# A change to a kernel

A Trainium2 kernel in raw Bass. Each change is traced through the code before it is run; then its result is given, and at the end why.

## The inputs

From the reference program:

~~~python
D_MODEL = 1024
BATCH = 1
SEQ = 256
DEPTH = 2
PLE_DIM = 256
FOX_HEADS = 8
FOX_HEAD_DIM = 64
FOX_WIDTH = FOX_HEADS * FOX_HEAD_DIM
Q_BLOCK = 128
POOL_WINDOWS = (2, 4, 8, 16)
POOL_GROUPS = 4
POOL_GROUP_DIM = 128
POOL_WIDTH = POOL_GROUPS * POOL_GROUP_DIM
GDN_HEADS = 4
GDN_HEAD_DIM = 128
GDN_WIDTH = GDN_HEADS * GDN_HEAD_DIM
GDN_CONV = 4
GDN_CHUNK = 64
N_BRANCHES = 3
IN_SPLITS = (3 * FOX_WIDTH, FOX_HEADS, POOL_WIDTH, 3 * GDN_WIDTH, GDN_HEADS, GDN_HEADS, GDN_WIDTH, N_BRANCHES * D_MODEL)
IN_WIDTH = sum(IN_SPLITS)
PEER_HEADS = 8
PEER_KEYS = 128
PEER_N_EXPERTS = PEER_KEYS * PEER_KEYS
PEER_QUERY_DIM = 256
PEER_HALF = PEER_QUERY_DIM // 2
PEER_TOPK = 16
PEER_TOKEN_BLOCK = 128
DEEPNORM_ALPHA = (2 * DEPTH) ** 0.25
DEEPNORM_BETA = (8 * DEPTH) ** -0.25
LN_EPS = 1e-5
RMS_EPS = 1e-6
L2_EPS = 1e-6
kernel_name = "hybrid_fox_pool_gdn_peer_deepnorm"
_drawn_inputs = setup_inputs
def setup_inputs(seed: int = 0) -> dict:
    key = jax.random.key(seed)
    ks = jax.random.split(key, 26)
    f32 = jnp.float32
    nrm = lambda k, shape, s: jax.random.normal(k, shape, f32) * s
    dt = jnp.exp(jax.random.uniform(ks[9], (DEPTH, GDN_HEADS), f32, math.log(1e-3), math.log(1e-1)))
    return {
        "x": nrm(ks[0], (BATCH, SEQ, D_MODEL), 1.0),
        "p": nrm(ks[1], (DEPTH, BATCH, SEQ, PLE_DIM), 1.0),
        "w_in": nrm(ks[2], (DEPTH, D_MODEL, IN_WIDTH), D_MODEL ** -0.5),
        "fox_fb": 3.0 + nrm(ks[3], (DEPTH, FOX_HEADS), 0.5),
        "pool_w": nrm(ks[4], (DEPTH, POOL_GROUPS, POOL_GROUP_DIM, POOL_GROUP_DIM), POOL_GROUP_DIM ** -0.5),
        "pool_scale": 1.0 + nrm(ks[5], (DEPTH, POOL_WIDTH), 0.1),
        "gdn_conv": nrm(ks[6], (DEPTH, GDN_CONV, 1, 3 * GDN_WIDTH), GDN_CONV ** -0.5),
        "gdn_a_log": jnp.log(jax.random.uniform(ks[7], (DEPTH, GDN_HEADS), f32, 1.0, 16.0)),
        "gdn_dt_bias": dt + jnp.log(-jnp.expm1(-dt)),
        "gdn_norm": 1.0 + nrm(ks[8], (DEPTH, GDN_HEAD_DIM), 0.05),
        "w_branch": nrm(ks[10], (DEPTH, N_BRANCHES, FOX_WIDTH, D_MODEL), FOX_WIDTH ** -0.5),
        "w_out": nrm(ks[11], (DEPTH, D_MODEL, D_MODEL), D_MODEL ** -0.5 * DEEPNORM_BETA),
        "ln1_g": 1.0 + nrm(ks[12], (DEPTH, D_MODEL), 0.05),
        "ln1_b": nrm(ks[13], (DEPTH, D_MODEL), 0.02),
        "peer_wq": nrm(ks[14], (DEPTH, D_MODEL, PEER_HEADS * PEER_QUERY_DIM), D_MODEL ** -0.5),
        "peer_k1": nrm(ks[15], (DEPTH, PEER_HEADS, PEER_KEYS, PEER_HALF), PEER_HALF ** -0.5),
        "peer_k2": nrm(ks[16], (DEPTH, PEER_HEADS, PEER_KEYS, PEER_HALF), PEER_HALF ** -0.5),
        "peer_u": nrm(ks[17], (DEPTH, PEER_N_EXPERTS, D_MODEL), D_MODEL ** -0.5),
        "peer_v": nrm(ks[18], (DEPTH, PEER_N_EXPERTS, D_MODEL), DEEPNORM_BETA),
        "ple_gate": nrm(ks[19], (DEPTH, D_MODEL, D_MODEL), D_MODEL ** -0.5),
        "ple_proj": nrm(ks[20], (DEPTH, PLE_DIM, D_MODEL), PLE_DIM ** -0.5 * DEEPNORM_BETA),
        "ln2_g": 1.0 + nrm(ks[21], (DEPTH, D_MODEL), 0.05),
        "ln2_b": nrm(ks[22], (DEPTH, D_MODEL), 0.02),
    }
def setup_inputs(seed=0):
    import zlib
    import numpy as np
    out = dict(_drawn_inputs(seed))
    spreads = {}
    factors = {}
    for name, (base, spread) in spreads.items():
        noise = np.random.default_rng([zlib.crc32(name.encode()), seed]).standard_normal(out[name].shape)
        drawn = base * np.exp(spread * noise) if base else spread * noise
        out[name] = __import__('jax').numpy.asarray(drawn.astype(out[name].dtype))
    for name, factor in factors.items():
        out[name] = (out[name] * factor).astype(out[name].dtype)
    return out
~~~

## The kernel

This version passes the check below. Parts that the changes do not touch are left out, as marked.

~~~python
import itertools
from contextlib import ExitStack
import numpy as np
import concourse.bass as bass
from concourse import mybir
F32 = mybir.dt.float32
F32R = mybir.dt.float32r
U32 = mybir.dt.uint32
ALU = mybir.AluOpType
ACT = mybir.ActivationFunctionType
AX_X = mybir.AxisListType.X
P = 128
D = 1024
KT = D // P
T = 256
NB = T // P
DEPTH = 2
PLE = 256
FH, FD = 8, 64
GH, GD = 4, 128
# ... lines 21 to 24 left out
EH, KEYS, TOPK = 8, 128, 16
NE = KEYS * KEYS
# ... lines 27 to 30 left out
CAND_RUNS = ((0, 1, 16), (1, 1, 8), (2, 1, 5), (3, 1, 4), (4, 1, 3), (5, 3, 2), (8, 8, 1))
NCAND = sum(n * w for _, n, w in CAND_RUNS)
# ... lines 33 to 38 left out
C_BAND = C_LEV + LEVELS * CHUNK
C_IOTA = C_BAND + 3 * 4 * P
C_SIGN = C_IOTA + 64
NCONST = C_SIGN + 16
# ... lines 43 to 45 left out
Q_PW = Q_WS + KT * 16
Q_PT = Q_PW + 512
NPARAM = Q_PT + 2 * T
# ... lines 49 to 55 stand in the diff
    s += [("smallT",), ("pool", 0), ("pool", 1), ("small", 0), ("small", 1), ("softplus",)]
    s += [("gdn", 0, 0), ("gdn", 0, 1), ("cum", 0), ("cum", 1), ("cumT",)]
# ... lines 58 to 74 left out
    def br(n):
        return [[("br", n, c, b) for b in range(2)] for c in range(2)]
    chain = []
    for lev in range(1, LEVELS):
        chain.append([("y", lev, c) for c in range(2)])
        chain.append([(k, lev, c) for k in (("ty", "uy") if lev < LEVELS - 1 else ("uy",)) for c in range(2)])
# ... lines 81 to 88 left out
    for i in range(max(len(chain), len(fill))):
        s += chain[i] if i < len(chain) else []
        s += fill[i] if i < len(fill) else []
# ... lines 92 to 115 stand in the diff
def group_list():
    g = []
    for kind in ("pool", "gdn0", "gdn1", "gdn2", "z", "fq", "fk", "fv"):
        if kind in ("fq", "fk"):
            g.append(([(kind, 0), (kind, 1)], True, [None, (kind, 0), None, (kind, 1)]))
        elif kind[:3] == "gdn":
            st = [("gdn", int(kind[3]), p) for p in range(2)]
# ... lines 123 to 125 left out
    for kind, n in (("gate", 0), ("gate", 1), ("br", 0), ("br", 1), ("gate", 2), ("br", 2)):
        if kind == "gate":
            g += [([(kind, n, c, 0), (kind, n, c, 1)], True, [None, None, None, (kind, n, c, 1)]) for c in range(2)]
# ... lines 129 to 142 stand in the diff
PIECES = [(i, j) for i, g in enumerate(GROUPS) for j in range(len(g[2]))]
# ... lines 144 to 150 stand in the diff
        late = st[len(st) // 2] if lo else st[0]
        for j, step in enumerate((st[0], st[0], late, late)):
            at.setdefault(step, []).append((b, j))
    return at
def put_splits(at, step, places):
    for j, at_step in enumerate(places):
# ... lines 157 to 182 stand in the diff
        def sb(name, cols, dt=F32):
            return ctx.enter_context(nc.sbuf_tensor(name, [P, cols], dt))
        def sem(name):
            return ctx.enter_context(nc.semaphore(name))
        cst = sb("cst", NCONST)
# ... lines 188 to 199 left out
        hT = hidden_r.rearrange("p (i k t) -> p i k t", i=2, k=KT)
# ... lines 201 to 219 left out
        lt, att, Um = (at(7168 + 1024 * i, 512).rearrange("p (b n) -> p b n", b=2) for i in range(3))
# ... lines 221 to 232 left out
        DT = at(20492, 512).rearrange("p (b n) -> p b n", b=2)
        osq = at(20492, 512)
# ... lines 235 to 240 stand in the diff
        scs = scs_flat.rearrange("p (b l n) -> p b l n", b=2, l=16)
        sl = at(14336, 256).rearrange("p (s n) -> p s n", s=2)
        tv = at(14592, 32).rearrange("p (s k) -> p s k", s=2)
        tif = at(14624, 32).rearrange("p (s k) -> p s k", s=2)
        cand, candi = at(14656, NCAND), at(14720, NCAND)
        top, posf, idxf, texp = (at(14784 + 16 * i, 16) for i in range(4))
        eq = at(14848, TOPK * NCAND).rearrange("p (k c) -> p k c", k=TOPK)
# ... lines 248 to 250 left out
        posu = sb("posu", TOPK, U32)
        idxu = sb("idxu", NB * RANKS, U32)
# ... lines 253 to 271 left out
        psum = ctx.enter_context(nc.psum_tensor("psum", [P, NBANK, 512], F32))
# ... lines 273 to 278 left out
        after = cst[:, C_AFTER:C_AFTER + P]
# ... lines 280 to 289 left out
        def over(ap, n):
            return ap.unsqueeze(2).broadcast_to([ap.shape[0], ap.shape[1], n])
        def each(ap, n):
            return ap.unsqueeze(1).broadcast_to([ap.shape[0], n, ap.shape[1]])
        ident_in, consts_in, consts_back, out_sent = sem("ident_in"), sem("consts_in"), sem("consts_back"), sem("out_sent")
        x_in = [sem(f"x_in{b}") for b in range(NB)]
        params_in, ln_in = sem("params_in"), sem("ln_in")
        piece_in = [sem(f"piece_in{i}") for i in range(RAWS)]
        piece_used, w_hi_ready = sem("piece_used"), sem("w_hi_ready")
        w_lo_ready, pool_lo_ready = sem("w_lo_ready"), sem("pool_lo_ready")
        act_hi_ready, small_hi_ready, small_lo_ready = (sem(n) for n in ("act_hi_ready", "small_hi_ready", "small_lo_ready"))
        bank_filled = [sem(f"bank_filled{i}") for i in range(NBANK)]
        bank_drained = [sem(f"bank_drained{i}") for i in range(NBANK)]
        dve_step, act_step = sem("dve_step"), sem("act_step")
        sp_neg, sp_exp, sp_one, sp_ln, logs_ready = (sem(n) for n in ("sp_neg", "sp_exp", "sp_one", "sp_ln", "logs_ready"))
        ecum_ready, dt_ready, conv_ready, silu_ready = (sem(n) for n in ("ecum_ready", "dt_ready", "conv_ready", "silu_ready"))
        sq_ready, ss_ready, rs_ready = (sem(n) for n in ("sq_ready", "ss_ready", "rs_ready"))
        u_init, x1_ready, x_ready = (sem(n) for n in ("u_init", "x1_ready", "x_ready"))
        fmax_ready, fexp_ready = sem("fmax_ready"), sem("fexp_ready")
# ... lines 309 to 315 stand in the diff
        dot_ready, dot_used, diag_ready, row_used = (sem(n) for n in ("dot_ready", "dot_used", "diag_ready", "row_used"))
        acc_filled, acc_drained, base_ready = sem("acc_filled"), sem("acc_drained"), sem("base_ready")
# ... lines 318 to 322 left out
        def filled(L, step):
            b, use = place(L, step)
            return bank_filled[b], use + 1
        def drained(L, step):
            b, use = place(L, step)
            return bank_drained[b], use + 1
# ... lines 329 to 344 left out
        def lo_ready(L, piece):
            if piece in POOL_LO:
                return pool_lo_ready, L * len(POOL_LO) + POOL_LO.index(piece) + 1
            return w_lo_ready, L * len(DVE_LO) + DVE_LO.index(piece) + 1
        def split_at(L, step):
# ... lines 350 to 361 stand in the diff
                return [brT[:, 0, i, 2 * step[1]:2 * step[1] + 2, :] for i in range(2)]
            b = step[1]
            return [brT[:, 1 if kind == "foT" else 0, i, :, b * P:(b + 1) * P] for i in range(2)]
        block = ctx.enter_context(nc.Block())
        @block.sync
        def _(sp):
            sp.dma_start(cst[:, C_ID:C_ID + P], consts[:, C_ID:C_ID + P]).then_inc(ident_in, 16)
# ... lines 369 to 383 left out
        def _(pool):
# ... lines 385 to 387 left out
            for L in range(DEPTH):
                for step in STEPS:
# ... lines 390 to 398 left out
                    if step == ("at", 1):
                        pool.wait_ge(cum_out, 16 * (L + 1))
                        pool.wait_ge(*filled(L, ("t4", 3, 1)))
# ... lines 402 to 404 left out
                        pool.dma_start(ckeys, every.broadcast_to([P, FH, T])).then_inc(ckeys_in, 16)
                        pool.wait_ge(cdiag_in, 16 * (L + 1))
                        nc.gpsimd.tensor_tensor(cdiag, cdiag, each(cmask, FH), ALU.add).then_inc(cmask_added, 1)
                        pool.wait_ge(ckeys_in, 16 * (L + 1))
                        nc.gpsimd.tensor_tensor(ckeys[:, :, P:T], ckeys[:, :, P:T], each(cmask, FH), ALU.add).then_inc(cmask_added, 1)
                    if kind == "y" and step[2] and step[1] < LEVELS - 1:
                        pool.wait_ge(*dense_consts(L))
                        for c in range(2):
# ... lines 413 to 420 stand in the diff
                    if step == ("select", 0):
                        pool.wait_ge(h1_ready, NB * (L + 1))
                        pool.dma_start(lnr[:, :], lnrows[L, 1]).then_inc(ln_in, 16)
# ... lines 424 to 432 stand in the diff
                        if n == RANKS - 1 and L + 1 < DEPTH:
                            pool.wait_ge(*filled(L, ("pp", 1, 1)))
                            pool.dma_start(par[:, :], params[L + 1]).then_inc(params_in, 16)
                    if kind == "experts":
                        b = step[1]
                        n0 = (L * NB + b) * RANKS
                        with pool.Fori(0, EH) as r:
# ... lines 440 to 447 stand in the diff
                                    pool.wait_ge(idx_staged, r * 2 + (L * 2 * EH + i // RING + 1))
                                    pool.nop(nofuse=True)
                                nc.gpsimd.indirect_dma_start(
                                    slots[i % RING][:, :], None, experts[:, :],
                                    bass.IndirectOffsetOnAxis(stage[:, i:i + 1], 0)).then_inc(slot_in[i % RING], 16)
                    if kind == "ln2" and step[1] == 1 and L + 1 < DEPTH:
                        pool.wait_ge(acc_filled, NB * (L + 1))
                        pool.dma_start(cst[:, C_DMASK:C_DMASK + 2 * D], consts[:, C_DMASK:C_DMASK + 2 * D]).then_inc(consts_back, 16)
                        pool.wait_ge(h2_ready, NB * (L + 1))
                        pool.dma_start(lnr[:, :], lnrows[L + 1, 0]).then_inc(ln_in, 16)
        @block.tensor
        def _(pe):
            mm, tp = nc.tensor.matmul, nc.tensor.transpose
            pe.wait_ge(ident_in, 16)
            def split(L, g, j):
                n = split_number(L, (g, j))
                pe.wait_ge(*lo_ready(L, (g, j)))
                return w_hi[:, n % HIS, :], w_lo[:, raw_slot(L, (g, j)), :]
            def whole(L, g, j):
                pe.wait_ge(*loaded(L, (g, j)))
                return raw[:, raw_slot(L, (g, j)), :]
            def read(L, g, j, last):
                if GROUPS[g][2][j] is None:
                    last.then_inc(piece_used, 1)
            def mm3(dst, left, right, start, stop):
                mm(dst, left[0], right[0], start=start, stop=False)
                mm(dst, left[0], right[1], start=False, stop=False)
                return mm(dst, left[1], right[0], start=False, stop=stop)
            def token_major(L, g, pieces, src, blocks, kt, uses):
                for j in pieces:
                    w = split(L, g, j)
                    for ps, b in blocks:
                        for i in range(2):
                            k = 2 * (j - pieces[0]) + i
                            last = mm3(ps, [src[:, i2, k, b * P:(b + 1) * P] for i2 in range(2)], [x[:, i * 512:(i + 1) * 512] for x in w], k == 0, k == kt - 1)
                        if j == pieces[-1]:
                            ends[b] = last
# ... lines 485 to 497 stand in the diff
                for k in range(KT):
                    last = mm3(ps[:, i * T:(i + 1) * T], [x[:, k * P:(k + 1) * P] for x in w], [hT[:, i2, k, :] for i2 in range(2)], k == 0, k == KT - 1)
                read(L, g, j, last)
                return last
# ... lines 502 to 512 left out
            for L in range(DEPTH):
                for step in STEPS:
# ... lines 515 to 531 left out
                    if kind == "experts":
# ... lines 533 to 538 left out
                        def weigh(r, i, ends):
                            pe.wait_ge(diag_ready, r * TOPK + (n0 + i + 2))
# ... lines 541 to 549 left out
                        pe.wait_ge(acc_filled, L * NB + b + 1)
                        pe.sem_inc(row_used, 1)
                        continue
# ... lines 553 to 559 stand in the diff
                        blocks = []
                        for b in range(2):
                            bk, use = place(L, ("pg", c, b))
                            if j == 0:
                                pe.wait_ge(bank_drained[bk], use)
                            blocks.append((psum[:, bk, :], b))
                        gate_piece(L, c, j, blocks)
                        if j == 3:
                            for b in range(2):
                                ends[b].then_inc(bank_filled[place(L, ("pg", c, b))[0]], 1)
# ... lines 570 to 572 left out
                    bk, use = place(L, step)
# ... lines 574 to 600 left out
                    elif kind == "smallT":
                        pe.wait_ge(small_lo_ready, L + 1)
                        for b in range(2):
                            for q in range(2):
                                pe.wait_ge(*drained(L, ("hT", b, q)))
# ... lines 606 to 611 left out
                    elif kind in ("pool", "z", "fv", "gate"):
                        token_major(L, g, range(4), hT, blocks, KT, True)
                    elif kind == "wq0":
                        for q in range(2):
# ... lines 616 to 622 stand in the diff
                        b = step[1]
                        pe.wait_ge(logs_ready, L + 1)
# ... lines 625 to 801 left out
        def _(act):
            AC = nc.scalar.activation
            links = [0]
            def link(ins, r=None):
                links[0] += 1
                ins.then_inc(act_step, 1)
                act.wait_ge(act_step, links[0] if r is None else r * ROW_LINKS + links[0])
                if r is not None:
                    act.nop(nofuse=True)
# ... lines 811 to 822 left out
            act.sem_inc(dot_used, TOPK)
            for L in range(DEPTH):
                for step in STEPS:
# ... lines 826 to 828 left out
                    if step == ("hT", 0, 0):
                        act.wait_ge(params_in, 16 * (L + 1))
                        AC(w_small[:, 0, :], par[:, Q_WS:Q_WS + KT * 16], ACT.Copy).then_inc(small_hi_ready, 1)
                    if L == 0 and step == ("smallT",):
                        for piece in first_group(0):
                            split_hi(*piece)
                    if step == ("ln2", 0):
                        for piece in first_group(L + 1):
# ... lines 837 to 842 stand in the diff
                        act.wait_ge(sp_neg, L + 1)
                        AC(spe, spz, ACT.Exp).then_inc(sp_exp, 1)
# ... lines 845 to 861 left out
                    if kind == "texp":
                        act.wait_ge(top_ready, L * 2 * EH + step[1] + 1)
                        AC(texp, texp, ACT.Exp).then_inc(texp_ready, 1)
                        continue
                    if kind == "row":
                        _, r, i = step
                        n = r * TOPK + i
                        n0, g0 = L * NB * RANKS, L * NB * EH
                        if i == 0:
                            act.wait_ge(wts_ready, g0 + r + 1)
                        act.wait_ge(dot_ready, n0 + n + 1)
                        AC(gel[:, i:i + 1], dots[:, i:i + 1], ACT.Gelu).then_inc(dot_used, 1)
                        act.wait_ge(dot_used, n0 + n + 1 + TOPK)
# ... lines 875 to 882 stand in the diff
                        n0 = (L * NB + step[1]) * RANKS
                        g0 = (L * NB + step[1]) * EH
                        b = step[1]
                        def head(r, beside, looped=True):
                            act.wait_ge(wts_ready, r + (g0 + 1))
                            act.nop(nofuse=True)
                            AC(wst[:, :], wts[:, bass.ds(r * TOPK + b * RANKS, TOPK)], ACT.Copy).then_inc(wts_staged, 1)
                            act.wait_ge(wts_staged, r + (L * EH + 1))
                            act.nop(nofuse=True)
                            for i in range(TOPK):
                                act.wait_ge(dot_ready, r * TOPK + (n0 + i + 1))
# ... lines 894 to 901 left out
                                if i == 12 and beside == "select":
                                    act.wait_ge(top_ready, r + (g0 + AHEAD + 1))
                                    act.nop(nofuse=True)
                                    AC(texp, texp, ACT.Exp).then_inc(texp_ready, 1)
# ... lines 906 to 913 left out
                        head(EH - 2, "norm", False)
                        head(EH - 1, None, False)
                        continue
# ... lines 917 to 923 stand in the diff
                        act.wait_ge(*drained(L, step))
                        AC(ecum[:, b, :], cpos[:, b, :], ACT.Exp).then_inc(ecum_ready, 1)
                        continue
# ... lines 927 to 1005 left out
                    elif kind == "pt":
                        _, b, hp = step
                        w = 2 * (b + 1) * P
                        last = AC(fP[:, hp % 2, 0:w], ps[:, 0:w], ACT.Copy)
                    elif kind == "gate":
                        _, n, c, b = step
# ... lines 1012 to 1017 stand in the diff
                    elif kind == "wq":
                        k = 2 * step[2]
                        last = AC(qpT[:, k:k + 2, :], ps.rearrange("p (k t) -> p k t", k=2), ACT.Copy)
# ... lines 1021 to 1029 left out
                    last.then_inc(done, 1)
# ... lines 1031 to 1035 left out
        def _(dve):
            TT, TS, STT, CP = nc.vector.tensor_tensor, nc.vector.tensor_scalar, nc.vector.scalar_tensor_tensor, nc.vector.tensor_copy
            links = [0]
            def link(ins, r=None):
                links[0] += 1
                ins.then_inc(dve_step, 1)
# ... lines 1042 to 1047 stand in the diff
                    last = nc.vector.max(tv[:, s, 0:8], sl[:, s, :])
                link(last, r)
# ... lines 1050 to 1069 left out
                for a, n, w in CAND_RUNS:
                    for dst, src in ((cand, tv), (candi, tif)):
                        o_ = dst[:, col:col + n * w].rearrange("p (n w) -> p n w", n=n)
                        last = TT(o_, over(src[:, 0, a:a + n], w), each(src[:, 1, 0:w], n), ALU.add)
                    col += n * w
# ... lines 1075 to 1097 stand in the diff
                link(nc.vector.tensor_reduce(tsum[:, :], texp, AX_X, ALU.add), r)
                link(nc.vector.reciprocal(trec[:, :], tsum[:, :]), r)
                TS(wts[:, bass.ds(g * TOPK, TOPK)], texp, trec[:, 0:1], None, ALU.mult).then_inc(wts_ready, 1)
            def statistics(src):
# ... lines 1102 to 1105 left out
                TS(mv[:, 1:2], mv[:, 1:2], LN_EPS, None, ALU.add).then_inc(var_ready, 1)
                yield
            def norm(src, r, b, n, ready):
# ... lines 1109 to 1111 left out
                STT(h[:, b, :], r, rstd[:, 0:1], lnr[:, D:2 * D], ALU.mult, ALU.add).then_inc(ready, 1)
# ... lines 1113 to 1116 left out
            def split_lo(L, piece):
                n, s = split_number(L, piece), raw_slot(L, piece)
                dve.wait_ge(w_hi_ready, n + 1)
                TT(w_lo[:, s, :], raw[:, s, :], w_hi[:, n % HIS, :].bitcast(F32), ALU.subtract).then_inc(w_lo_ready, 1)
            dve.sem_inc(diag_ready, 1)
            for L in range(DEPTH):
# ... lines 1123 to 1129 stand in the diff
                    if kind == "softplus":
                        dve.wait_ge(*drained(L, ("small", 1)))
                        dve.wait_ge(consts_in, 16)
                        link(TT(spy, sm[:, :, 0:12], each(cst[:, C_SIGN:C_SIGN + 12], 2), ALU.mult))
                        STT(spz, spy, -1.0, spy, ALU.mult, ALU.min).then_inc(sp_neg, 1)
# ... lines 1135 to 1137 left out
                        TS(spu, spe, 1.0, None, ALU.add).then_inc(sp_one, 1)
# ... lines 1139 to 1188 left out
                    if kind == "select":
                        dve.wait_ge(*drained(L, ("sc", 0, step[1])))
# ... lines 1191 to 1194 left out
                        continue
                    if kind == "row":
# ... lines 1197 to 1214 stand in the diff
                        continue
                    if kind == "experts":
                        b = step[1]
                        n0 = (L * NB + b) * RANKS
                        def head(r, beside, looped):
                            choose = iter(())
                            if beside == "select":
                                choose = select_head(L, r + (b * EH + AHEAD), r if looped else None)
                            elif beside == "norm":
                                choose = itertools.chain(statistics(base[:, 0, :]), norm(base[:, 0, :], base[:, 0, :], 0, L * 4 + 3, h2_ready))
                            for i in range(TOPK):
                                dve.wait_ge(dot_used, r * TOPK + (n0 + i + 1))
                                dve.wait_ge(slot_in[i % RING], r * 32 + (n0 // RING + i // RING + 1) * 16)
# ... lines 1228 to 1244 left out
                    bk, use = place(L, step)
                    done = bank_drained[bk]
# ... lines 1247 to 1260 left out
                    if step in HI_STEPS:
# ... lines 1262 to 1267 left out
                        elif kind == "oT":
                            last = STT(lo, ps.rearrange("p (k t) -> p k t", k=4), par[:, Q_NORM:Q_NORM + 1], hi.bitcast(F32), ALU.mult, ALU.subtract)
# ... lines 1270 to 1275 stand in the diff
                    elif kind == "cum":
                        b = step[1]
                        dve.wait_ge(*filled(L, step))
                        TS(cneg[:, b, :], ps[:, 0:12], -1.0, None, ALU.mult)
                        CP(cpos[:, b, :], ps[:, 8:16]).then_inc(done, 1)
                    elif kind == "gbc":
                        b = step[1]
                        dve.wait_ge(*drained(L, ("cum", b)))
                        dve.wait_ge(*filled(L, step))
# ... lines 1285 to 1420 left out
        for kind, (rb, tb) in enumerate(((0, 0), (0, 1), (1, 1))):
# ... lines 1422 to 1431 left out
def kernel(x, p, w_in, fox_fb, pool_w, pool_scale, gdn_conv, gdn_a_log, gdn_dt_bias, gdn_norm, w_branch, w_out,
# ... lines 1433 to 1451 left out
    for L in range(DEPTH):
        def put(step, w, by_tile=False):
# ... lines 1454 to 1458 left out
        for step, start in zip((("pool", 0), ("gdn", 0, 0), ("gdn", 1, 0), ("gdn", 2, 0), ("z", 0), ("fq", 0), ("fk", 0), ("fv", 0)), columns):
# ... lines 1460 to 1468 left out
        for hd in range(EH):
# ... lines 1470 to 1472 left out
        for hd in range(EH):
# ... lines 1474 to 1481 left out
        small = np.concatenate([w_in[L][:, o_f:o_f + FH], w_in[L][:, o_a:o_a + GH], w_in[L][:, o_b:o_b + GH]], 1)
# ... lines 1483 to 1487 left out
    experts = np.concatenate([peer_u.reshape(DEPTH * NE, D), peer_v.reshape(DEPTH * NE, D)], 1)
# ... lines 1489 to 1497 left out
~~~

## The check

Each version is built for the chip and then run in the instruction-level simulator with its race detector on. The run must end, and the outputs must be finite and agree with the reference within bounds. A version can fail by a data race, a semaphore race, a deadlock, NaN or inf, wrong values, a read of memory that it has not written, or a refusal by the build. The simulator fills memory that was never written with NaN and refuses most reads of bytes that still belong to an earlier tile.

## Change 1, to the kernel above

~~~diff
--- before.py
+++ after.py
@@ -49,7 +49,9 @@
 RING = 8
 RANKS = EH * TOPK
 AHEAD = 2
-SELECT_LINKS = 20
+SELECT_LINKS = 24
+RAW_HEADS = 3
+HALF = TOPK // 2
 ROW_LINKS = TOPK
 def steps():
     s = [("hT", b, q) for b in range(2) for q in range(2)]
@@ -92,24 +94,25 @@
     s += tail
     s += sum(br(2), [])
     s += [("mT", b, q) for b in range(2) for q in range(2)]
-    s += [("out", 0, 0), ("out", 0, 1), ("out", 1, 0), ("stats", 0), ("ln1", 0), ("out", 1, 1), ("stats", 1)]
-    s += [("pp", 0, 0), ("h1T", 0, 0), ("h1T", 0, 1), ("ln1", 1), ("pp", 1, 0), ("wq0", 0), ("h1T", 1, 0), ("h1T", 1, 1)]
-    s += [("sc", 0, 0), ("pp", 0, 1), ("wq0", 1), ("sc", 1, 0), ("pp", 1, 1), ("select", 0)]
-    s += [("wqh", 0, 1), ("wq", 0, 1), ("sc", 0, 1), ("sc", 1, 1), ("texp", 0), ("select", 1)]
-    s += [("wqh", 1, 0), ("wq", 1, 0), ("sc", 0, 2), ("sc", 1, 2), ("texp", 1)]
-    s += [("pgw", 0, j) for j in range(4)]
-    beside = {(hd - 3, 3): [("wqh", hd // 2, hd % 2)] for hd in range(3, EH)}
-    beside |= {(hd - 3, 6): [("wq", hd // 2, hd % 2)] for hd in range(3, EH)}
-    beside |= {(hd - 3, 9): [("sc", 0, hd), ("sc", 1, hd)] for hd in range(3, EH)}
-    beside[0, 5] = [("pg", 0, 0), ("pg", 0, 1)]
-    beside |= {(5, 3 + 3 * j): [("pgw", 1, j)] for j in range(4)}
-    beside[5, 12] += [("pg", 1, 0), ("pg", 1, 1)]
+    s += [("out", 0, 0), ("out", 0, 1), ("out", 1, 0), ("stats", 0), ("ln1", 0), ("out", 1, 1)]
+    s += [("h1T", 0, 0), ("h1T", 0, 1), ("h1hi", 0), ("stats", 1), ("ln1", 1), ("wq0", 0), ("sc", 0, 0)]
+    s += [("h1T", 1, 0), ("h1T", 1, 1), ("select", 0), ("h1hi", 1), ("wq0", 1), ("sc", 1, 0), ("texp", 0)]
+    s += [("wqh", 0, 1), ("wq", 0, 1), ("sc", 0, 1), ("sc", 1, 1)]
+    s += [("wqh", 1, 0), ("wq", 1, 0), ("sc", 0, 2), ("sc", 1, 2)]
+    beside = {(0, 9): [("wqh", 1, 1)], (0, 12): [("wq", 1, 1)], (0, 14): [("sc", 0, 3), ("sc", 1, 3)]}
+    beside |= {(hd - 3, 3): [("wqh", hd // 2, hd % 2)] for hd in range(4, EH)}
+    beside |= {(hd - 3, 6): [("wq", hd // 2, hd % 2)] for hd in range(4, EH)}
+    beside |= {(hd - 3, 9): [("sc", 0, hd), ("sc", 1, hd)] for hd in range(4, EH)}
+    beside |= {(5, 1): [("pp", 0, 0), ("pp", 1, 0)], (5, 4): [("pp", 0, 1), ("pp", 1, 1)]}
+    beside |= {at: [("pgw", 0, j)] for j, at in enumerate(((5, 7), (5, 10), (5, 13), (6, 0)))}
+    beside |= {at: [("pgw", 1, j)] for j, at in enumerate(((6, 4), (6, 7), (6, 10), (6, 13)))}
+    beside |= {(6 + c, 2 - c): [("pg", c, 0), ("pg", c, 1)] for c in range(2)}
     for r in range(EH):
         for i in range(TOPK):
             s += [("row", r, i)] + beside.get((r, i), [])
     s += [("ln2", 0), ("experts", 1), ("ln2", 1)]
     return s
-NO_BANK = {"softplus", "onorm", "stats", "ln1", "ln2", "select", "texp", "wqh", "pgw", "row", "experts"}
+NO_BANK = {"softplus", "onorm", "stats", "ln1", "ln2", "select", "texp", "h1hi", "wqh", "pgw", "row", "experts"}
 STEPS = steps()
 FILLS = [s for s in STEPS if s[0] not in NO_BANK]
 NBANK = 6
@@ -129,14 +132,16 @@
         else:
             g.append(([(kind, n, c, b) for c in range(2) for b in range(2)], True, [None, (kind, n, 0, 1), None, (kind, n, 1, 1)]))
     g += [([("out", c, 0), ("out", c, 1)], True, [None, None, None, ("out", c, 1)]) for c in range(2)]
+    for hd in range(EH):
+        if hd:
+            made = ("wq", hd // 2, hd % 2)
+            g.append(([made], hd >= RAW_HEADS, [None, made]))
+        else:
+            g.append(([("wq0", 0), ("wq0", 1)], False, [("wq0", 1), ("wq0", 1)]))
+        g.append(([("sc", 0, hd), ("sc", 1, hd)], False, [("sc", 1, hd)]))
     g.append(([("pp", c, b) for b in range(2) for c in range(2)], False, [("pp", 0, 1), ("pp", 1, 1)]))
-    for hd in range(EH):
-        made = [("wq", hd // 2, hd % 2)] if hd else [("wq0", 0), ("wq0", 1)]
-        g.append((made, True, [None, made[-1]]))
-        g.append(([("sc", 0, hd), ("sc", 1, hd)], False, [("sc", 1, hd)]))
-        if hd in (2, EH - 1):
-            c = int(hd > 2)
-            g.append(([("pg", c, 0), ("pg", c, 1)], True, [None, None, None, ("pg", c, 1)]))
+    for c in range(2):
+        g.append(([("pg", c, 0), ("pg", c, 1)], True, [None, None, None, ("pg", c, 1)]))
     return g
 GROUPS = group_list()
 GROUP_OF = {step: i for i, g in enumerate(GROUPS) for step in g[0]}
@@ -144,7 +149,7 @@
 SPLIT_PIECES = [(i, j) for i, j in PIECES if GROUPS[i][1]]
 COUNTED = [(i, j) for i, j in PIECES if GROUPS[i][2][j] is None]
 def dense_splits(lo):
-    order = [i for i, g in enumerate(GROUPS) if g[1] and g[0][0][0] not in ("wq0", "wq", "pg")]
+    order = [i for i, g in enumerate(GROUPS) if g[1] and g[0][0][0] not in ("wq", "pg")]
     at = {}
     for a, b in zip(order, order[1:]):
         st = GROUPS[a][0]
@@ -157,26 +162,23 @@
         at.setdefault(at_step, []).append((GROUP_OF[step], j))
 def splits():
     at = dense_splits(False)
-    put_splits(at, ("wq0", 0), (("out", 0, 1), ("out", 1, 1)))
-    put_splits(at, ("wq", 0, 1), (("pp", 1, 0), ("pp", 0, 1)))
-    put_splits(at, ("wq", 1, 0), (("wqh", 0, 1), ("wq", 0, 1)))
-    put_splits(at, ("pg", 0, 0), (("sc", 0, 1), ("select", 1), ("wqh", 1, 0), ("wqh", 1, 0)))
-    for hd in range(3, EH):
+    put_splits(at, ("wq", 1, 1), [("row", 0, i) for i in (4, 6)])
+    for hd in range(4, EH):
         put_splits(at, ("wq", hd // 2, hd % 2), [("row", hd - 3, i) for i in (0, 2)])
-    put_splits(at, ("pg", 1, 0), [("row", 5, i) for i in (1, 4, 7, 10)])
+    put_splits(at, ("pg", 0, 0), [("row", 5, i) for i in (4, 7, 10, 13)])
+    put_splits(at, ("pg", 1, 0), [("row", 6, i) for i in (1, 4, 7, 10)])
     return at
 def lo_splits():
     at = dense_splits(True)
-    put_splits(at, ("wq0", 0), (("out", 1, 0), ("pp", 0, 0)))
-    put_splits(at, ("wq", 1, 0), (("wqh", 0, 1), ("wqh", 0, 1)))
-    put_splits(at, ("pg", 0, 0), (("texp", 0),) * 4)
-    for hd in range(3, EH):
+    put_splits(at, ("wq", 1, 1), [("row", 0, i) for i in (8, 10)])
+    for hd in range(4, EH):
         put_splits(at, ("wq", hd // 2, hd % 2), [("row", hd - 3, i) for i in (1, 3)])
-    put_splits(at, ("pg", 1, 0), [("row", 5, i) for i in (2, 5, 8, 11)])
+    put_splits(at, ("pg", 0, 0), [("row", 5, i) for i in (5, 8, 11, 14)])
+    put_splits(at, ("pg", 1, 0), [("row", 6, i) for i in (2, 5, 8, 11)])
     return at
 SPLIT_AT = splits()
 LO_SPLIT_AT = lo_splits()
-POOL_LO = [(GROUP_OF["wq", 0, 1], j) for j in range(2)]
+POOL_LO = [(GROUP_OF["wq", 1, 1], j) for j in range(2)]
 DVE_LO = [piece for piece in SPLIT_PIECES if piece not in POOL_LO]
 def build(nc, x, weights, params, lnrows, consts, experts, cum_rows, out):
     with ExitStack() as ctx:
@@ -235,6 +237,7 @@
         rr = at(1024, 2048).rearrange("p (b d) -> p b d", b=2)
         slots = [at(2 * D * i, 2 * D) for i in range(4)] + [at(21516 + 2 * D * i, 2 * D) for i in range(2)]
         slots += [at(15648, 2 * D), cst[:, C_DMASK:C_DMASK + 2 * D]]
+        h1w = slots[7].rearrange("p (k t) -> p k t", k=KT)
         qpT = at(20320, 1024).rearrange("p (k t) -> p k t", k=4)
         base = at(8192, 2048).rearrange("p (b d) -> p b d", b=2)
         scs_flat = at(10240, 4096)
@@ -309,7 +312,7 @@
         cum_out, ckeys_in, cdiag_in, cmask_added = (sem(n) for n in ("cum_out", "ckeys_in", "cdiag_in", "cmask_added"))
         oss_ready, ors_ready, on_ready = (sem(n) for n in ("oss_ready", "ors_ready", "on_ready"))
         merged_ready, var_ready, rstd_ready = (sem(n) for n in ("merged_ready", "var_ready", "rstd_ready"))
-        h1_ready, h2_ready = sem("h1_ready"), sem("h2_ready")
+        h1_ready, h2_ready, h1_hi_ready, h1_lo_ready = (sem(n) for n in ("h1_ready", "h2_ready", "h1_hi_ready", "h1_lo_ready"))
         top_ready, texp_ready, idx_ready, wts_ready = (sem(n) for n in ("top_ready", "texp_ready", "idx_ready", "wts_ready"))
         slot_in = [sem(f"slot_in{i}") for i in range(RING)]
         idx_staged, wts_staged = sem("idx_staged"), sem("wts_staged")
@@ -350,12 +353,12 @@
             return [(L, piece) for piece in SPLIT_AT.get(step, ())]
         def first_group(L):
             return [(L, (0, j)) for j in range(len(GROUPS[0][2]))] if L < DEPTH else []
-        HI_STEPS = [st for st in FILLS if st[0] in ("hT", "h1T", "mT", "poolmix", "foT", "oT")]
+        HI_STEPS = [st for st in FILLS if st[0] in ("hT", "mT", "poolmix", "foT", "oT")]
         def hi_count(L, step):
             return L * len(HI_STEPS) + HI_STEPS.index(step) + 1
         def split_target(step):
             kind = step[0]
-            if kind in ("hT", "h1T", "mT"):
+            if kind in ("hT", "mT"):
                 _, b, q = step
                 return [hT[:, i, 4 * q:4 * q + 4, b * P:(b + 1) * P] for i in range(2)]
             if kind == "poolmix":
@@ -413,8 +416,15 @@
                             pool.wait_ge(*filled(L, ("y", step[1], c)))
                         for b in range(2):
                             nc.gpsimd.tensor_tensor(heads(Xm[:, b, :]), heads(lt[:, b, :]), each(lev(step[1] + 1), GH), ALU.mult).then_inc(x_ready, 1)
-                    if step == ("pp", 0, 1):
-                        for piece in POOL_LO:
+                    if kind == "h1hi":
+                        b = step[1]
+                        tok = slice(b * P, (b + 1) * P)
+                        for q in range(2):
+                            ks = slice(4 * q, 4 * q + 4)
+                            pool.wait_ge(h1_hi_ready, 2 * (L * NB + b) + q + 1)
+                            nc.gpsimd.tensor_tensor(hT[:, 1, ks, tok], h1w[:, ks, tok], hT[:, 0, ks, tok].bitcast(F32), ALU.subtract).then_inc(h1_lo_ready, 1)
+                    for piece in LO_SPLIT_AT.get(step, ()):
+                        if piece in POOL_LO:
                             n, rs = split_number(L, piece), raw_slot(L, piece)
                             pool.wait_ge(w_hi_ready, n + 1)
                             nc.gpsimd.tensor_tensor(w_lo[:, rs, :], raw[:, rs, :], w_hi[:, n % HIS, :].bitcast(F32), ALU.subtract).then_inc(pool_lo_ready, 1)
@@ -424,9 +434,11 @@
                     if kind == "row":
                         _, r, i = step
                         n = r * TOPK + i
-                        if i == 0:
-                            pool.wait_ge(idx_ready, L * NB * EH + r + 1)
+                        if i % HALF == 0:
+                            pool.wait_ge(idx_ready, 2 * (L * NB * EH + r) + i // HALF + 1)
                         pool.wait_ge(row_used, L * NB * RANKS + n + 1)
+                        if n == RING - 1:
+                            pool.wait_ge(*filled(L, ("wq", 1, 0)))
                         nc.gpsimd.indirect_dma_start(
                             slots[n % RING][:, :], None, experts[:, :],
                             bass.IndirectOffsetOnAxis(idxu[:, n:n + 1], 0)).then_inc(slot_in[n % RING], 16)
@@ -440,8 +452,8 @@
                             for i in range(TOPK):
                                 pool.wait_ge(row_used, r * TOPK + (n0 + i + 1))
                                 pool.nop(nofuse=True)
-                                if i == 0:
-                                    pool.wait_ge(idx_ready, r + ((L * NB + b) * EH + 1))
+                                if i % HALF == 0:
+                                    pool.wait_ge(idx_ready, r * 2 + (2 * (L * NB + b) * EH + i // HALF + 1))
                                     pool.nop(nofuse=True)
                                 if i % RING == 0:
                                     nc.gpsimd.tensor_copy(stage[:, i:i + RING], idxu[:, bass.ds(r * TOPK + (b * RANKS + i), RING)]).then_inc(idx_staged, 1)
@@ -485,13 +497,19 @@
                     if uses and j != pieces[-1]:
                         read(L, g, j, last)
             def first_query(L, ps, b):
-                g = GROUP_OF["wq0", b]
                 for i in range(2):
-                    w = split(L, g, i)
+                    w = whole(L, GROUP_OF["wq0", b], i)
                     for k in range(KT):
-                        last = mm3(ps[:, i * P:(i + 1) * P], [x[:, k * P:(k + 1) * P] for x in w], [hT[:, i2, k, b * P:(b + 1) * P] for i2 in range(2)], k == 0, k == KT - 1)
-                    if b:
-                        read(L, g, i, last)
+                        last = mm(ps[:, i * P:(i + 1) * P], w[:, k * P:(k + 1) * P], h1w[:, k, b * P:(b + 1) * P], start=k == 0, stop=k == KT - 1)
+                return last
+            def query_half(L, g, ps, i):
+                if GROUPS[g][1]:
+                    pe.wait_ge(h1_lo_ready, 4 * (L + 1))
+                    return feature_half(L, g, ps, i, i)
+                w = whole(L, g, i)
+                for k in range(KT):
+                    last = mm(ps[:, i * T:(i + 1) * T], w[:, k * P:(k + 1) * P], h1w[:, k, :], start=k == 0, stop=k == KT - 1)
+                read(L, g, i, last)
                 return last
             def feature_half(L, g, ps, j, i):
                 w = split(L, g, j)
@@ -553,7 +571,7 @@
                     if kind == "wqh":
                         bk, use = place(L, ("wq",) + step[1:])
                         pe.wait_ge(bank_drained[bk], use)
-                        feature_half(L, GROUP_OF[("wq",) + step[1:]], psum[:, bk, :], 0, 0)
+                        query_half(L, GROUP_OF[("wq",) + step[1:]], psum[:, bk, :], 0)
                         continue
                     if kind == "pgw":
                         _, c, j = step
@@ -616,7 +634,7 @@
                             pe.wait_ge(*drained(L, ("h1T", step[1], q)))
                         last = first_query(L, ps, step[1])
                     elif kind == "wq":
-                        last = feature_half(L, g, ps, 1, 1)
+                        last = query_half(L, g, ps, 1)
                     elif kind in ("gdn", "fq", "fk"):
                         last = feature_major(L, g, ps, step[-1])
                     elif kind == "cum":
@@ -837,6 +855,14 @@
                             split_hi(*piece)
                     if kind in ("select", "stats", "wqh", "pgw"):
                         continue
+                    if kind == "h1hi":
+                        b = step[1]
+                        tok = slice(b * P, (b + 1) * P)
+                        for q in range(2):
+                            ks = slice(4 * q, 4 * q + 4)
+                            act.wait_ge(*drained(L, ("h1T", b, q)))
+                            AC(hT[:, 0, ks, tok], h1w[:, ks, tok], ACT.Copy).then_inc(h1_hi_ready, 1)
+                        continue
                     if step in (("softplus",), ("tr", 0, 0), ("mT", 0, 0), ("ln2", 1)) or kind == "onorm":
                         roots()
                     if kind == "softplus":
@@ -875,8 +901,8 @@
                         link(AC(gw[:, i:i + 1], gel[:, i:i + 1], ACT.Copy, scale=wts[:, n:n + 1]))
                         act.wait_ge(row_used, n0 + n + RING - 3)
                         AC(diag[:, i % 4, :], ident, ACT.Copy, scale=gw[:, i:i + 1]).then_inc(diag_ready, 1)
-                        if i == 12:
-                            act.wait_ge(top_ready, g0 + r + AHEAD + 1)
+                        if i in ((6, 13) if r == 0 else (12,)):
+                            act.wait_ge(top_ready, g0 + (r + AHEAD if i > 6 else 1) + 1)
                             AC(texp, texp, ACT.Exp).then_inc(texp_ready, 1)
                         continue
                     if kind == "experts":
@@ -917,7 +943,7 @@
                     ps = bank(L, step)
                     bk, use = place(L, step)
                     done = bank_drained[bk]
-                    if kind in ("small", "lt", "at", "ty", "uy", "dS", "br", "out"):
+                    if kind in ("small", "lt", "at", "ty", "uy", "dS", "br", "out") or step == ("h1T", 0, 1):
                         continue
                     if kind == "cum":
                         b = step[1]
@@ -1012,6 +1038,9 @@
                         if n == 2:
                             act.wait_ge(*drained(L, ("br", 0, c, b)))
                         last = AC(gates[:, n % 2, b, c * 512:(c + 1) * 512], ps, ACT.Sigmoid)
+                    elif kind == "h1T":
+                        _, b, q = step
+                        last = AC(h1w[:, 4 * q:4 * q + 4, b * P:(b + 1) * P], ps.rearrange("p (k t) -> p k t", k=4), ACT.Copy)
                     elif kind == "wq0":
                         b = step[1]
                         last = AC(qpT[:, 0:2, b * P:(b + 1) * P], ps[:, 0:2 * P].rearrange("p (k t) -> p k t", k=2), ACT.Copy)
@@ -1042,6 +1071,15 @@
                 dve.wait_ge(dve_step, links[0] if r is None else r * SELECT_LINKS + links[0])
                 if r is not None:
                     dve.nop(nofuse=True)
+            def numbers(L, g, half, r):
+                ks = slice(half * HALF, (half + 1) * HALF)
+                link(CP(posf[:, ks], posu[:, ks]), r)
+                link(TT(eq[:, ks, :], each(cst[:, C_IOTA:C_IOTA + NCAND], HALF), over(posf[:, ks], NCAND), ALU.is_equal), r)
+                yield
+                link(TT(eq[:, ks, :], eq[:, ks, :], each(candi, HALF), ALU.mult), r)
+                yield
+                link(nc.vector.tensor_reduce(idxf[:, ks], eq[:, ks, :], AX_X, ALU.add), r)
+                TS(idxu[:, bass.ds(g * TOPK + half * HALF, HALF)], idxf[:, ks], float(L * NE), None, ALU.add).then_inc(idx_ready, 1)
             def select_head(L, g, r=None):
                 link(CP(sl, scs_flat[:, bass.ds(g * 2 * KEYS, 2 * KEYS)].rearrange("p (s n) -> p s n", s=2)), r)
                 for s in range(2):
@@ -1075,23 +1113,16 @@
                 link(last, r)
                 yield
                 link(nc.vector.max(top[:, 0:8], cand), r)
-                yield
                 link(nc.vector.max_index(posu[:, 0:8], top[:, 0:8], cand), r)
                 yield
+                yield from numbers(L, g, 0, r)
+                yield
                 link(nc.vector.match_replace(cand, top[:, 0:8], cand, -3e38), r)
-                yield
                 link(nc.vector.max(top[:, 8:16], cand), r)
                 TS(texp, top, top[:, 0:1], None, ALU.subtract).then_inc(top_ready, 1)
                 link(nc.vector.max_index(posu[:, 8:16], top[:, 8:16], cand), r)
                 yield
-                link(CP(posf, posu[:, :]), r)
-                link(TT(eq, each(cst[:, C_IOTA:C_IOTA + NCAND], TOPK), over(posf, NCAND), ALU.is_equal), r)
-                yield
-                link(TT(eq, eq, each(candi, TOPK), ALU.mult), r)
-                yield
-                link(nc.vector.tensor_reduce(idxf, eq, AX_X, ALU.add), r)
-                yield
-                TS(idxu[:, bass.ds(g * TOPK, TOPK)], idxf, float(L * NE), None, ALU.add).then_inc(idx_ready, 1)
+                yield from numbers(L, g, 1, r)
                 n = L * 2 * EH + g + 1
                 dve.wait_ge(texp_ready, n)
                 dve.nop(nofuse=True)
@@ -1123,7 +1154,8 @@
                 for step in STEPS:
                     kind = step[0]
                     for piece in LO_SPLIT_AT.get(step, ()):
-                        split_lo(L, piece)
+                        if piece in DVE_LO:
+                            split_lo(L, piece)
                     if L == 0 and step == ("smallT",):
                         for piece in first_group(0):
                             split_lo(*piece)
@@ -1197,18 +1229,21 @@
                         _, r, i = step
                         n = r * TOPK + i
                         if i == 0:
-                            choose = select_head(L, r + AHEAD)
+                            choose = itertools.chain(select_head(L, 1), select_head(L, AHEAD)) if r == 0 else select_head(L, r + AHEAD)
                         dve.wait_ge(dot_used, L * NB * RANKS + n + 1)
                         dve.wait_ge(*landed(L, n))
                         slot = slots[n % RING]
                         nc.vector.tensor_tensor_reduce(slot[:, 0:D], slot[:, 0:D], h[:, 0, :], 1.0, 0.0, ALU.mult, ALU.add, dots[:, i:i + 1]).then_inc(dot_ready, 1)
-                        if i == 0:
+                        if r == 0 and i in (1, 8):
+                            dve.wait_ge(*drained(L, ("sc", 0, 1 if i == 1 else AHEAD)))
+                        if r and i == 0:
                             if r + AHEAD < EH:
                                 dve.wait_ge(*drained(L, ("sc", 0, r + AHEAD)))
                             elif r + AHEAD == EH:
                                 for hd in range(EH):
                                     dve.wait_ge(*drained(L, ("sc", 1, hd)))
-                        next(choose, None)
+                        for _ in range(1 if r else 0 if i == 0 else 2):
+                            next(choose, None)
                         if i == TOPK - 1:
                             for _ in choose:
                                 pass
@@ -1270,6 +1305,9 @@
                         else:
                             last = TT(lo, ps.rearrange("p (k t) -> p k t", k=4), hi.bitcast(F32), ALU.subtract)
                         last.then_inc(done, 1)
+                    elif step == ("h1T", 0, 1):
+                        dve.wait_ge(*filled(L, step))
+                        CP(h1w[:, 4:8, 0:P], ps.rearrange("p (k t) -> p k t", k=4)).then_inc(done, 1)
                     elif kind == "small":
                         dve.wait_ge(*filled(L, step))
                         TT(sm[:, step[1], :], ps[:, 0:16], par[:, Q_BIAS:Q_BIAS + 16], ALU.add).then_inc(done, 1)
~~~

### Trace

1. The diff, in order.
- `SELECT_LINKS` 20→24; new `RAW_HEADS`, `HALF`=8.
- `steps()`: new `h1hi`; `select 1` and `texp 1` removed; `pp` and `pgw` moved into rows 5 and 6; head 3 into row 0.
- `NO_BANK` gains `h1hi`.
- `group_list`: heads 0–2 unsplit, `pp` and `pg` last; `wq0` release steps are both `("wq0",1)`.
- `splits`/`lo_splits`: new places; `POOL_LO` becomes `("wq",1,1)`.
- `h1w` is a view of `slots[7]`, i.e. `cst[:, C_DMASK:C_DMASK+2*D]`.
- New semaphores `h1_hi_ready`, `h1_lo_ready`; `h1T` leaves `HI_STEPS`.
- Pool: `hT` low half, `idx_ready` per half, a wait at `n == RING-1`.
- PE: `first_query` and `query_half` on `raw` and `h1w`.
- ACT: `h1hi` copy, Exp at i=6,13 in row 0, `h1T` drain into `h1w`.
- DVE: `numbers`, two chained heads in row 0, drain of `("h1T",0,1)`.

2. Does `SELECT_LINKS` match? Removed links: `posf`, two `eq`, `idxf` = 4. `numbers` has 4 links and runs twice = 8. 20−4+8 = 24, equal to the constant.

3. `idx_ready`. Each head now increments twice, 32 per layer. Pool waits `2*(L*16+r) + i//8 + 1`: L=0, r=0 gives 1 and 2; r=7 gives 15 and 16. In the loop, `r*2 + 2*(L*2+b)*8 + i//8+1` at b=1, r=0 is 17, 18: head 8. L=1 starts at 33. Each value names the right half.

4. Pacing of row 0. Yields removed from the printed part: 2+4 = 6; added: 1+1+2+2 = 5 net of the kept ones, so 2 before/after `numbers` and 4 inside. The old single head was paced over 16 rows with a flush, so a head has about 14–15 segments; lines 1050–1069 are left out and fix the exact number. Row 0 offers 2×15 = 30 `next` calls plus the flush. Head 1's tail does `dve.wait_ge(texp_ready, n)` near call 14–16, i=7 or 8. ACT's Exp at i=6 waits `top_ready ≥ g0+2`, raised three segments before the tail, near i=6. ACT row 6 needs `dot_ready` of n=6 and, for its `diag`, `row_used` from PE's earlier rows. DVE's `dot_used` wait at n+1 is pre-credited by `TOPK`. No cycle forms. Head 2's tail falls at i=14–15 or in the flush; ACT's Exp at i=13 waits `top_ready ≥ 3`, raised around i=12–13. While ACT waits, does DVE row 14 need ACT? `dot_used ≥ 15` is met by the credit. Row 14's slot needs `row_used ≥ 15`, which concerns rows 8 back. It proceeds.

5. Is the read of head 2's scores ordered? The segment ending head 1 runs on into head 2's `CP(sl, scs_flat...)`, possibly at i=7, before the wait placed at i=8. `("sc",0,2)` precedes row 0 in `STEPS`. If DVE drains it, program order with earlier links covers it; if ACT does, `texp_ready` of ACT's i=6, which DVE waits on just before, follows that drain on a strict FIFO queue. The drain engine is in left-out lines; both readings give an order.

6. `texp_ready`/`top_ready` counts. Removed: `("texp",1)`. Row 0 now issues two Exps (heads 1, 2); rows 1–7 issue heads 3–9 with wait `r+3`. Head 0 comes from `("texp",0)`. The total through row 7 is 10, as before.

7. Writes of `h1w`. ACT writes (0,0), (1,0), (1,1); DVE writes (0,1). These overlay the dense constants at `C_DMASK`. `h1T` follows `ln1`, behind `out`, `mT` and all branches, so earlier readers are behind the chain. `first_query` waits `drained(("h1T",b,q))`, incremented by the writers. `query_half` unsplit reads all tokens: `wqh` follows `("wq0",1)` on PE, whose waits covered b=1. Written before read.

8. The gather into `slots[7]` at n=7. Readers of `h1w`: PE up to `("wq",1,0)`, closed by `pool.wait_ge(*filled(L,("wq",1,0)))` with matmuls completing in order. Pool's subtractions read it too. ACT `h1hi` reads are behind `h1_hi_ready`, which Pool waited on. Pool's own `tensor_tensor` reads, issued at `h1hi`, have no printed wait on `h1_lo_ready` from Pool before the DMA. Only PE waits on it, at `("wqh",1,1)`, after row (0,9). Between them on the Pool queue stand seven gathers and many waits. The Trainium skill (GPSIMD Engine Reference) says consecutive Pool instructions are no barrier between cores. A race report here is possible.

9. `POOL_LO` timing and a cycle check. Hi splits of `("wq",1,1)` sit at ACT rows (0,4), (0,6); Pool lo splits at rows (0,8), (0,10). The printed order puts the lo loop before the row's gather. Pool at row 8 waits `w_hi_ready` from ACT row 4: ACT row 3 needs gathers ≤3, issued. PE `("wqh",1,1)` after row (0,9) needs piece 0, done at Pool row 8. Piece 1 at Pool row 10 waits on ACT row 6; PE uses it after (0,12). Pool runs ahead of ACT, so nothing closes a loop, provided the raw piece is loaded; the loader's slot release is left out.

10. DVE lo splits versus PE. `("pgw",0,0)` after row (5,7) needs lo from DVE row (5,5); j=3 after (6,0) needs (5,14). `("pgw",1,j)` at (6,4),(6,7),(6,10),(6,13) need (6,2),(6,5),(6,8),(6,11). Each lo follows its hi by one row. Order of `DVE_LO` equals group order. The `beside` keys of rows 5–7, (5,1),(5,4),(5,7),(5,10),(5,13),(6,0),(6,2),(6,4),(6,7),(6,10),(6,13),(7,1), are distinct, so none of their steps is lost. Banks taken by `pgw` ahead: `pg` 0 is drained at (6,2), before `pgw` 1 at (6,4).

11. Operand types on PE. New matmuls take `raw` as stationary and `h1w` as moving. `h1w` comes from `cst`, float32. `raw` is read without a bitcast in `split_lo`, beside `w_hi.bitcast(F32)`, so it is float32. Both sides agree; outputs are 128 or 256 columns within a bank. `each`/`over` shapes in `numbers` are [128,8,50] (NCAND = 16+8+5+4+3+6+8 = 50). Legal.

12. Moved `pp`. Pool's reload of `par` at n=127 waits `filled(("pp",1,1))`, still earlier. `pg` reads `hT`, whose low half PE awaited at `h1_lo_ready ≥ 4(L+1)`; the writes to `hT` follow `out`, the last reader of the `mT` contents, through `ln1`. The target of the `pp` drain (`base` at 8192, after slot 3's end at 8192) is left out. `first_query` no longer calls `read`, and its piece 0 is no longer in `COUNTED`; `wqh` piece 0 stays counted and is read. Consistent.

13. DVE and ACT dispatch of `h1hi`. ACT continues. The DVE loop has no printed `h1hi` branch; lines 1139–1188 and 1228–1244 are left out, and they decide whether `place(L, step)` is reached for a bankless step. No finding follows from printed lines.

14. Weighing. Link, index and Exp counts agree; no certain deadlock was found. The riskiest new access is the gather into `slots[7]` over `h1w`: closed for PE by the `filled(("wq",1,0))` wait, open only for Pool's earlier reads on the same queue. That race is possible, not certain. A pass is the slightly likelier outcome, with a data race next.

Verdict before the run: it passes the check (chance of passing: 55 in 100).

### Result

The version failed with a data race.

~~~text
RaceCondition: Single-core race (core 0)
WRITE(cst) without proper synchronization with prior op READ(cst) which is Pool instruction #22, but this WRITE is only synchronized with Pool instructions through #21. The current op is SDMA packets on SWDGE queue 0 (qPoolDynamic) engines 0,1,2,3,4,5,6,7,8,9,10,11,12,13,14,15 (#13 on engine 0).
Prior Instruction I-534 :  PL TensorTensor wait:S[h1_hi_ready]>=1 out=[dt.float32r@hidden_r_set+2048:[[4096, 128], [256, 4], [1, 128]]] in=[dt.float32@cst_set+896:[[3024, 128], [256, 4], [1, 128]], dt.float32@hidden_r_set:[[4096, 128], [256, 4], [1, 128]]] op=AluOpType.subtract  update:S[h1_lo_ready]++1
Current Instruction I-576 :  PL DMACopy out=[dt.float32@cst_set+896:[[3024, 128], [1, 2048]]] in=[dt.float32@experts_dram_set:[[2048, 32768], [1, 2048]], dt.uint32@idxu_set+7:[[256, 128], [1, 1]], R[Pool_last_index_574]] queue=qPoolDynamic mode=Copy oob_is_err=True cce_op=AluOpType.bypass single_packet=False ant_dge_precooked=False  update:S[slot_in7]+=16
~~~

## Trying a fix

Step 8 found it. Prior I-534 is Pool's first `h1hi` subtraction, reading `h1w` at `cst_set+896`; current I-576 is the gather with index `idxu_set+7` into `slots[7]`. Pool needs the subtractions' own completion count: `h1_lo_ready` at `4 * (L + 1)`, beside the added `wq` wait.

~~~diff
--- before.py
+++ after.py
@@ -439,4 +439,5 @@
                         pool.wait_ge(row_used, L * NB * RANKS + n + 1)
                         if n == RING - 1:
+                            pool.wait_ge(h1_lo_ready, 4 * (L + 1))
                             pool.wait_ge(*filled(L, ("wq", 1, 0)))
                         nc.gpsimd.indirect_dma_start(
~~~

Two blocks times two halves give four increments a layer, so the count covers every Pool read of `h1w` before gather 7; later gathers into `slots[7]` follow on the same queue. All four subtractions stand earlier in Pool's order and need nothing from that gather, so no cycle arises. ACT's copies are covered by `h1_hi_ready`, PE's reads by `filled`. The remaining risk is a second fault in the moved steps, behind this first report. Chance of passing: 72 in 100.

The patched version passed the check.

The run confirms that the added wait clears the report and that no second fault hid behind it in the simulator; the patched version was not run on a chip. The patch cures the fault: gather 7 overwrites every column of `h1w`, so it needs all four subtractions of the layer. Only an overlap of that gather with unfinished subtractions is given up, and that overlap was the fault.

## Why change 1 failed

The rule comes from the message: issue order on the Pool queue does not order a DMA's write after an earlier Pool compute instruction's read; a wait that rests on that read's completion, or an explicit drain, must stand between them. `filled(L, ("wq", 1, 0))` does not rest on it, because head 2 is below `RAW_HEADS` and `query_half` skips its wait on `h1_lo_ready`. Before the change the same gather stood there, but `h1w` and the Pool subtractions that read it did not exist.

As to a chip, the Trainium skill (GPSIMD Engine Reference) says completion does not hold back the next Pool instruction. Whether the gather could overtake across seven earlier gathers and their waits was not run.

The trace in hindsight. Step 8 found the exact pair, then closed with "A race report here is possible", and step 14 repeated "possible, not certain". Step 8 had already stated that only PE waits on `h1_lo_ready`, after row (0,9), yet it let distance ("seven gathers and many waits") soften the finding. The printed code settles it: `hd >= RAW_HEADS` is false for head 2, so the wait on `("wq", 1, 0)` cannot stand in for the missing one. A missing order does not depend on timing, so the forecast should have been a data race.

Step 4 miscounted the yields. The change removes 2+3 = 5, not 6, and adds 1+2+2 = 5; the written sum 1+1+2+2 is 6. A head keeps its number of segments. Step 1 lists head 3 as moved into row 0; it already stood there, at (0, 3), (0, 6) and (0, 9), and only moved later, to (0, 9), (0, 12) and (0, 14). The trace named no second fault, and the patched version showed none.

To carry over. When a change lets a Pool compute instruction read bytes that a later Pool-issued DMA overwrites, look for a wait chain to the DMA from the completion semaphore of that instruction, or of a later Pool compute instruction. If every wait before the DMA traces back elsewhere and no explicit drain stands between, forecast a data race, however many instructions lie between.
